# A change to a kernel

A Trainium2 kernel in Tile. Each change is traced through the code before it is run; then its result is given, and at the end why.

## The inputs

From the reference program:

~~~python
D_MODEL = 1024
BATCH = 1
SEQ = 512
DEPTH = 1
HEAD_DIM = 64
NSA_HEADS = 8
NSA_KV_GROUPS = 2
NSA_HPG = NSA_HEADS // NSA_KV_GROUPS
RWKV_HEADS = 8
D_NSA = NSA_HEADS * HEAD_DIM
D_RWKV = RWKV_HEADS * HEAD_DIM
D_MIX = D_NSA + D_RWKV
D_KV = NSA_KV_GROUPS * HEAD_DIM
CMP_BLOCK = 32
CMP_STRIDE = 16
CMP_HIDDEN = 128
SEL_BLOCK = 64
SEL_TOPN = 16
WINDOW = 512
Q_BLOCK = 128
N_BUCKETS = 32
MAX_DISTANCE = 128
LORA_W = 64
LORA_A = 64
LORA_G = 128
D_FF = 2816
CONV_W = 3
NORM_EPS = 1e-6
GN_EPS = 64e-5
NEG_INF = -1e30
FORCE_SCORE = 1e9
NSA_SPLITS = (D_NSA, D_KV, D_KV, D_KV, D_KV, D_KV, D_KV, 3 * NSA_HEADS)
RWKV_SPLITS = (D_RWKV, D_RWKV, D_RWKV, LORA_W, LORA_A, LORA_G)
D_NSA_IN = sum(NSA_SPLITS)
D_RWKV_IN = sum(RWKV_SPLITS)
D_IN = D_NSA_IN + D_RWKV_IN
kernel_name = 'hymba_nsa_rwkv7_convffn'
_first_inputs = setup_inputs
_narrow_inputs = setup_inputs
~~~

The reference program's inputs, by name, type and shape:

~~~text
x: float32 [1, 512, 1024]
norm1_g: float32 [1, 1024]
w_in: float32 [1, 1024, 3096]
q_norm_g: float32 [1, 64]
k_norm_g: float32 [1, 3, 64]
cmp_pos: float32 [1, 2, 32, 64]
cmp_w1: float32 [1, 2, 2048, 128]
cmp_b1: float32 [1, 2, 128]
cmp_w2: float32 [1, 2, 128, 64]
cmp_b2: float32 [1, 2, 64]
rel_bias: float32 [32, 8]
rwkv_mu: float32 [1, 1792]
w0: float32 [1, 512]
w2: float32 [1, 64, 512]
a0: float32 [1, 512]
a2: float32 [1, 64, 512]
g2: float32 [1, 128, 512]
k_k: float32 [1, 512]
k_a: float32 [1, 512]
r_k: float32 [1, 8, 64]
ln_x_w: float32 [1, 512]
ln_x_b: float32 [1, 512]
w_out: float32 [1, 1024, 1024]
norm2_g: float32 [1, 1024]
ffn_up: float32 [1, 1024, 5632]
conv_w: float32 [1, 3, 5632]
conv_b: float32 [1, 5632]
ffn_down: float32 [1, 2816, 1024]
~~~

## The kernel

This version passes the check below. Parts that the changes do not touch are left out, as marked.

~~~python
import base64
import math
import zlib
from contextlib import ExitStack
import numpy as np
import concourse.bass as bass
import concourse.tile as tile
from concourse import mybir
from concourse._compat import with_exitstack
F32 = mybir.dt.float32
F32R = mybir.dt.float32r
AF = mybir.ActivationFunctionType
ALU = mybir.AluOpType
AX = mybir.AxisListType
T = 512
# ... lines 16 to 20 left out
for _n, _w in (("n1g", 8), ("n2g", 8), ("mu", 14), ("w0", 4), ("a0", 4), ("kk", 4), ("ka", 4), ("rk", 4),
               ("lnw", 4), ("lnb", 4), ("qg", 1), ("kg", 3), ("cb", 44), ("cw", 132)):
    FV[_n] = (_o, _w)
    _o += _w
# ... lines 25 to 31 stand in the diff
ORDER = [('nsa_take',),
         ('krv', 0),
         ('lora',),
# ... lines 35 to 39 left out
         ('nsa', 2, ('rw', 'py', 'ot', 'rp')),
# ... lines 41 to 49 left out
         ('nsa', 0, ('mm', 'ot', 'rp', 'rw')),
         ('nsa', 1, ('mm', 'rp', 'ot', 'rp')),
         ('norm',),
         ('v', 3),
         ('prep', 3),
# ... lines 55 to 64 stand in the diff
         ('key', 1, 0),
         ('query', 2),
         ('score', 1),
         ('attend', 0),
         ('key', 0, 1),
# ... lines 70 to 76 stand in the diff
         ('attend', 3),
         ('attend', 4),
         ('comp', 1),
# ... lines 80 to 102 left out
_TURNS = (
# ... lines 104 to 175 left out
    "a(n~fLy?x!;1mF2I_E&A=lyp76D;}~V^v-cT`F-ryJ6eyu)U8pbp!V;IqIQSAv@<+^w7y_g*0T#L|MHekd^EZGbx@tJio<n^HBV8%>O6UF<X$DK>"
    "gy1viZ5~gF8ZqOf|c`os(UIRIOD&IbzMCJ?vmd)s`FV13gagA$b%=iRq}nd&wj<z>|hRVXKZdW=e^uBz+do2tV+M4NhAr}`pp^EuH&)v#WD0kZ=X"
    "XxQCOyTeY#;UnQ87BfP44nDl^8Zf~hu>l`cQKeDG|ig8zQi%P8_M6z5-F=XfvlpZe|5rnXyC@ZPqgj|I<PH<SDvsj5_N8}O=)rpk^ZE!M$31K+^2"
    "l;lhu_qA>CK38*#>w=rL0K4yQYFGCLPJEu6*8R3q9PMMDXE|JC4Rg=7w2fam25UZi&uV$eR*Pf0p0{b*1O?62`=!+6?s-l_#Bs!TvU6l1>4A8rvA"
    "?@`zGGXp3byJ58!KbQRhz56e;O%qj3$@uGa2O*D3J>`fLioCuPP4~_|Nv;8z^qwa2;k#L+dL6@7pTY!j*8&)UAoRSXzdsSwWogb8)}a|KxSwu{wX"
    "|B4?5R>}$L^Z`?>6IjPEKvCGY5PHpm^#7w6n-sso1-TEE25tmt8;GXaF@hf}4Nn7K0k@!z?T5YK<s}RpFYh!=O9>(Qv+|p90ASH2KQ)xdfE3aD-d"
    "y%o9RC{Vc#8aG#=W8p#DwJRHAf6YVkX`b~Zk=v>WS4%72#KKD3f@wQBO?hiE1d+-yyGbT4-!c+zs~f>d>Jp>G>7Gk<#Ta-<>Mk_gxtY!$%5Og8lT"
    "9s3@5J7rT&+{eIki5(SN>Ho2tH+j@O7M<i;b*u0!Q-tEf@(@0`(I;)v@uadeTNG~hjXPY$S~y~J_PYcJ`vrlmv;b6%^Y?nhPIhiSSO-F31agL~iR"
    "GONz^C%70q<Ljyi_5&lu#lcoqg)Pj+xTmUXu|AgH%&nM|l<)9QHrp%eW+~-Ukr78(z0C}B>xM2;ujw`IrLJ#Yw!*rIPUP_agY&TNNqJIaW^OGp=g"
    "#&&#pjk%N7*P#?*F_-9T5<`Ul92FU=<||T-|kw=A6Y7RLO*X9S;-dIJ5g}U?X*;X7}H59;%1Tt%(Ouw=yH>#BLSbt!50+0i5CB>Fjvz6H7lGO<Yx"
    "<uG95r)|OKiP!)fBwdh)En!~;I=2o-+mm&XP5a;Lxe1vxXF;7}yJK>%1f~U?=IN}}gKEP6IssRb`G;=JT=c$<AL|bjC|3wRJp{=wz3Ea+ozfuV2Y"
    "M57_s_-SfV-NL_2J0pRJhx(XS8rNhZ-!5Q>u-Je?Yi5C?CyPic4;XshT!SPS)UWU>(q>lQ|h#MGTq>l7l-w*CQ`T0K@Dpr){LG8by}ghrPY9k-bV"
    "lZw7<MyrRtt{&s$3!kysO}dt1Y;g1fF6|K;M<Dcb)7F~bMV")
# ... lines 189 to 195 stand in the diff
    def new(self, ap, tag):
        self.tag[ap.tensor.name] = tag
        return ap
    def release(self, turns):
        turns = range(len(self.held)) if turns is None else turns
        assert sorted(turns) == list(range(len(self.held)))
        with self.tc.manual_schedule():
            for i in turns:
                self.held[i]()
        self.held = None
class _Eng:
    def __init__(self, eng, order, other=None):
        self._e, self._o, self._x = eng, order, other
# ... lines 209 to 218 left out
def hymba_kernel(ctx: ExitStack, tc: tile.TileContext, xT, wst, wf, wtA, wtB, wtC, fv, la, g2, relb, pos, cw1, cb1, cw2, cb2,
                 wout, fup, fdn, cc, bo, eye, oh, outT, tap=None, upto=99):
    nc = tc.nc
    order = _Order(tc)
    S, PE, SP = (_Eng(e, order) for e in (nc.scalar, nc.tensor, nc.sync))
    V, G = _Eng(nc.vector, order, nc.gpsimd), _Eng(nc.gpsimd, order, nc.vector)
    if tap is None:
        tap = lambda name, ap: None
    P = ctx.enter_context(tc.tile_pool(name="P", bufs=1))
    ps = ctx.enter_context(tc.tile_pool(name="ps", bufs=1, space=bass.MemoryType.PSUM))
    dram = ctx.enter_context(tc.tile_pool(name="dram", bufs=1, space=bass.MemoryType.DRAM))
    NH, NB2, NS = 35, 24, 8
    def T(shape, dt, tag, name, bufs):
        return order.new(P.tile(shape, dt, tag=tag, name=name, bufs=bufs), tag)
    def H(name, dt=F32):
        return T([128, 1024], dt, "H", name, NH)
    def t2(name, tag="t2"):
        return T([128, 528], F32, "w", name, NB2)
    def zz(name):
        return t2(name, "zz")
    def sm(name, n, tag="sm"):
        return T([128, 64], F32, "sm", name, NS)[:, :n]
    def PS(tag):
        return order.new(ps.tile([128, 512], F32, tag="ps", name=tag, bufs=8), "ps")
# ... lines 243 to 248 left out
        S.copy(out=hi[:, :n], in_=raw[:, :n])
# ... lines 250 to 259 left out
        PE.matmul(out, wh, xh, start=first, stop=False)
        PE.matmul(out, wh, xl, start=False, stop=False)
        PE.matmul(out, wl, xh, start=False, stop=last)
# ... lines 263 to 266 left out
    zcol = const([128, 1], F32, "zcol")
    S.activation(out=zcol, in_=wu[:, 0:1], func=AF.Identity)
    pwu = PS("wu")
    for _ in range(10):
        PE.matmul(pwu[:, 0:128], wu, wu, start=True, stop=True)
    def fvc(name, i=0, rows=slice(0, 128)):
        o, w = FV[name]
        return fvt[rows, o + i:o + i + 1]
# ... lines 275 to 278 left out
    SP.dma_start(cct, cc)
    def ccs(name):
        o, w = CC[name]
# ... lines 282 to 291 stand in the diff
    V.tensor_scalar(out=omm, in0=fvs("mu"), scalar1=-1.0, scalar2=1.0, op0=ALU.mult, op1=ALU.add)
    hka, omka, hw0, ha0 = (const([128, 4], F32, n) for n in ("hka", "omka", "hw0", "ha0"))
    for dst, n in ((hka, "ka"), (hw0, "w0"), (ha0, "a0")):
        V.tensor_scalar(out=dst, in0=fvs(n), scalar1=0.5, scalar2=None, op0=ALU.mult)
    V.tensor_scalar(out=omka, in0=hka, scalar1=-1.0, scalar2=1.0, op0=ALU.mult, op1=ALU.add)
    rstd = const([128, 4], F32, "rstd")
    rstdB = const([128, 512], F32, "rstdB")
    lat = T([128, 512], F32, "w", "lat", NB2)
    SP.dma_start(lat, la)
    LH = [T([128, 512], F32R, "w", n, NB2) for n in ("LHw", "LHa")]
    LL = T([128, 512], F32R, "w", "LL", NB2)
    TX = [T([128, 512], F32R, "w", n, NB2) for n in ("TXw", "TXa")]
    lrow = slice(0, 64), slice(64, 128)
# ... lines 305 to 307 left out
        V.tensor_tensor(out=LL[lrow[i]], in0=lat[lrow[i]], in1=LH[i][lrow[i]].bitcast(F32), op=ALU.subtract)
    g2t = T([128, 512], F32, "w", "g2t", NB2)
    SP.dma_start(g2t, g2)
    wcs = const([128, 4, 16], F32, "wcs")
    gates = const([128, 4, 8, 3], F32, "gates")
    SG = T([128, 512], F32, "w", "SG", NB2)
    def on(*op):
        return G if op in POOL else V
    def bc(ap, shape):
        return ap.broadcast_to(shape)
    def rstd_bcast(ss_sb, rs, rsB, tag):
        pst = PS(tag)
        for tt in range(4):
            PE.matmul(pst[:, tt:tt + 1], ss_sb[:, tt * 128:(tt + 1) * 128], ones, start=True, stop=True)
        V.tensor_scalar(out=rs, in0=pst[:, 0:4], scalar1=1.0 / 1024, scalar2=1e-6, op0=ALU.mult, op1=ALU.add)
        G.tensor_tensor(out=rs, in0=rs, in1=mhalf[:, 0:4], op=ALU.pow)
# ... lines 324 to 326 left out
        for tt in range(4):
# ... lines 328 to 331 left out
    X = []
    ssq = rstdB
    for kt in range(8):
# ... lines 335 to 341 left out
        S.activation(out=xh, in_=xr, func=AF.Identity, scale=fvc("n1g", kt))
        V.scalar_tensor_tensor(out=xl, in0=xr, scalar=fvc("n1g", kt), in1=xh.bitcast(F32), op0=ALU.mult,
                               op1=ALU.subtract)
        if kt == 0:
            S.activation(out=ssq, in_=xr, func=AF.Square)
        else:
            sq = t2("sq")[:, 0:512]
            S.activation(out=sq, in_=xr, func=AF.Square)
            G.tensor_tensor(out=ssq, in0=ssq, in1=sq, op=ALU.add)
        for half in range(2):
# ... lines 352 to 364 left out
    def shift_mix(f, out):
        p = proj_f(f)
        z = zz("z")
        V.tensor_tensor(out=z[:, 1:513], in0=p, in1=rstdB, op=ALU.mult)
        G.memset(z[:, 0:1], 0.0)
        zp = zz("zp")
        S.activation(out=zp[:, 0:512], in_=z[:, 0:512], func=AF.Copy, scale=fvc("mu", f))
# ... lines 372 to 374 left out
            b = b.rearrange("p (x y) -> p x y", y=out.shape[2])
        V.scalar_tensor_tensor(out=out, in0=a, scalar=omm[:, f:f + 1], in1=b, op0=ALU.mult, op1=ALU.add)
# ... lines 377 to 383 stand in the diff
        o.K, o.R = kr[:, 0:512], kr[:, 512:1024]
        shift_mix(2 + 3 * j, o.K)
        shift_mix(3 + 3 * j, o.R)
    def vproj(j):
        o = JJ[j]
        o.VV = H("VV")
        o.VVv = o.VV.rearrange("p (c s t) -> p c s t", c=16, s=2)
        G.memset(o.VVv[:, :, 0, :], 0.0)
# ... lines 392 to 407 stand in the diff
        lora2(pw, 0, j)
        sgw = t2("sgw")[:, 0:512]
        S.activation(out=sgw, in_=pw, func=AF.Tanh, scale=0.5, bias=hw0[:, j:j + 1])
        V.tensor_scalar(out=sgw, in0=sgw, scalar1=0.5, scalar2=0.5, op0=ALU.mult, op1=ALU.add)
        pa = PS("rp")
        lora2(pa, 1, j)
        a = t2("a")[:, 0:512]
        S.activation(out=a, in_=pa, func=AF.Tanh, scale=0.5, bias=ha0[:, j:j + 1])
        V.tensor_tensor_scan(out=sgw, data0=reset, data1=sgw, initial=0.0, op0=ALU.mult, op1=ALU.add)
        W = t2("W")
        Wv = W.rearrange(c16, c=16)
        G.memset(Wv[:, :, 0:1], 1.0)
        S.activation(out=Wv[:, :, 1:33], in_=sgw.rearrange(c16, c=16), func=AF.Exp, scale=-DEC)
        iW = t2("iW")[:, 0:512]
        S.activation(out=iW, in_=sgw, func=AF.Exp, scale=DEC)
        iW3 = iW.rearrange(c16, c=16)
        V.tensor_copy(wcs[:, j], Wv[:, :, 32])
        sq = t2("sqk")[:, 0:512]
        S.activation(out=sq, in_=K, func=AF.Square, scale=fvc("kk", j))
        pn = PS("rp")
        for tt in range(4):
            PE.matmul(pn[:, 2 * tt:2 * tt + 2], sq[:, tt * 128:(tt + 1) * 128], sel, start=True, stop=True)
        r8 = sm("r8", 8)
        V.tensor_scalar(out=r8, in0=pn[:, 0:8], scalar1=1e-24, scalar2=None, op0=ALU.max)
        G.tensor_tensor(out=r8, in0=r8, in1=mhalf[:, 0:8], op=ALU.pow)
        rb = t2("rbk")[:, 0:512]
        V.tensor_copy(rb.rearrange("p (h d) -> p h d", d=64),
                      bc(r8.rearrange("p (h o) -> p h o", o=1), [128, 8, 64]))
        pb = PS("rp")
        for tt in range(4):
            PE.transpose(out=pb[:, tt * 128:(tt + 1) * 128], in_=rb[:, tt * 128:(tt + 1) * 128], identity=ident)
        kkn = t2("kkn")[:, 0:512]
        V.scalar_tensor_tensor(out=kkn, in0=K, scalar=fvc("kk", j), in1=pb, op0=ALU.mult, op1=ALU.mult)
# ... lines 441 to 447 stand in the diff
                               op1=ALU.mult)
# ... lines 449 to 455 stand in the diff
        V.tensor_tensor(out=rl, in0=R, in1=rh.bitcast(F32), op=ALU.subtract)
        pbn = PS("rp")
        PE.matmul(pbn, bones, rh, start=True, stop=False)
        PE.matmul(pbn, bones, rl, start=False, stop=True)
        V.tensor_tensor(out=gr.bv[:, jj].rearrange(c16, c=16), in0=pbn.rearrange(c16, c=16), in1=VVv[:, :, 1, :],
                        op=ALU.mult)
        pt = PS("rp")
        for tt in range(4):
            PE.transpose(out=pt[:, tt * 128:(tt + 1) * 128], in_=Af[:, tt * 128:(tt + 1) * 128], identity=ident)
        S.copy(out=gr.At[:, jj], in_=pt.rearrange("p (a k) -> p a k", a=4))
        for half in range(2):
            pt = PS("rp")
# ... lines 468 to 474 stand in the diff
                            in0=BK[:, half * 512:half * 512 + 512].rearrange("p (c x) -> p c x", c=8),
                            in1=bc(Wv[:, 8 * half:8 * half + 8, 32:33], [128, 8, 64]), op=ALU.mult)
            pt = PS("rp")
# ... lines 478 to 497 stand in the diff
        Zd = dram.tile([2, 2, 16, 32, 32], F32, name=f"Zd{g}")
        Uh, Zh = H("U"), H("Z")
        for o in js:
            JJ[o].XT = H("XT").rearrange("p (h a x) -> p h a x", h=2, a=4)
        Ub = Uh.rearrange("p (s t) -> p s t", s=32)
        Zb, tmp = (Zh[:, i * 512:i * 512 + 512].rearrange("p (s t) -> p s t", s=16) for i in range(2))
# ... lines 504 to 510 stand in the diff
                p0 = 64 * par + 32 * c2
                SP.dma_start(Ub[p0:p0 + 32], Ld[c2].rearrange("s x t -> x s t"))
        for par in range(2):
# ... lines 514 to 529 stand in the diff
            V.tensor_tensor(out=tv, in0=bc(Zb[:, 0:r, jj:jj + 1], [128, r, n]),
                            in1=bc(Ub[:, jj:jj + 1, jj + 1:32], [128, r, n]), op=ALU.mult)
            V.tensor_tensor(out=Zb[:, 0:r, jj + 1:32], in0=Zb[:, 0:r, jj + 1:32], in1=tv, op=ALU.add)
        for par in range(2):
            SP.dma_start(Zd.rearrange("c j x (s e) t -> e (c j x) s t", e=2)[par], Zb[64 * par:64 * par + 64])
        for jj in range(2):
            o = JJ[js[jj]]
            xv = o.XT.rearrange("p h a x -> p (h a) x")
# ... lines 538 to 543 stand in the diff
            for tt in range(4):
# ... lines 545 to 652 stand in the diff
    post = const([128, 32], F32, "post")
    S.dma_start(post, pos)
    zt = zz("zt")[:, 0:512]
    G.memset(zt, 0.0)
# ... lines 657 to 661 left out
    def compress(kv):
        x2 = H("X2").rearrange("p (g t) -> p g t", g=2)
        p = proj_f(14 + kv)
        kz = zz("kz")[:, 0:512]
        V.tensor_tensor(out=kz, in0=p, in1=rstdB, op=ALU.mult)
# ... lines 667 to 679 left out
    def cmp_mlp():
# ... lines 681 to 690 left out
        c2 = t2("c2")
# ... lines 692 to 697 left out
        V.tensor_tensor(out=hx, in0=pc[:, 0:128], in1=cb1t, op=ALU.add)
        V.tensor_tensor(out=hu, in0=hx, in1=hx, op=ALU.mult)
        V.tensor_scalar(out=hu, in0=hu, scalar1=0.044715, scalar2=1.0, op0=ALU.mult, op1=ALU.add)
        V.tensor_tensor(out=hu, in0=hu, in1=hx, op=ALU.mult)
        S.activation(out=hu, in_=hu, func=AF.Tanh, scale=math.sqrt(2.0 / math.pi))
        V.scalar_tensor_tensor(out=hx, in0=hu, scalar=1.0, in1=hx, op0=ALU.add, op1=ALU.mult)
        V.tensor_scalar(out=hx, in0=hx, scalar1=0.5, scalar2=None, op0=ALU.mult)
        pt = PS("ot")
        PE.transpose(out=pt[:, 0:128], in_=hx, identity=ident)
        S.copy(out=hT, in_=pt[:, 0:128])
# ... lines 708 to 712 left out
        V.tensor_tensor(out=kcv, in0=pc2[0:64, 0:128], in1=cb2t, op=ALU.add)
        for kv in range(2):
            cmp_out(kv, kcv[:, kv * 64:kv * 64 + 64])
    def cmp_out(kv, kc):
        if kv == 0:
            sq, ss = sm("sqc", 64)[0:64], sm("ssc", 1)[0:64]
# ... lines 719 to 724 left out
            pt = PS("ot")
            PE.transpose(out=pt[:, 0:64], in_=kd.rearrange("p u d -> p (u d)"), identity=ident[0:64, 0:64])
            pv = pt[:, 0:64].rearrange("p (g c) -> p g c", g=2)
# ... lines 728 to 752 left out
    def nsa(ci, tags):
# ... lines 754 to 762 left out
        for tt in range(4):
# ... lines 764 to 766 left out
            sq = zz("sqn")
# ... lines 768 to 782 left out
            else:
                for br, a in ((0, 0), (1, 256)):
                    pv = p[:, a:a + 128].rearrange("p (g d) -> p g d", g=2)
# ... lines 786 to 791 left out
            V.tensor_reduce(out=ssq4[:, tt, o:o + nh], in_=sq[:, 0:nh * 64].rearrange("p (h d) -> p h d", d=64),
                            axis=AX.X, op=ALU.add)
    def nsa_norm():
        V.tensor_scalar(out=rq, in0=ssq4, scalar1=1.0 / 64, scalar2=1e-6, op0=ALU.mult, op1=ALU.add)
        for tt in range(4):
            G.tensor_tensor(out=rq[:, tt], in0=rq[:, tt], in1=mhalf[:, 0:12], op=ALU.pow)
        V.tensor_scalar(out=rq[:, :, 0:8], in0=rq[:, :, 0:8], scalar1=0.125, scalar2=None, op0=ALU.mult)
# ... lines 799 to 818 left out
    def keys(br, g):
        kd = zz("kdup")[:, 0:512].rearrange("p (a u d) -> p a u d", a=4, u=2)
        i = 8 + 2 * br + g
        G.tensor_tensor(out=kd, in0=bc(ksw[:, :, br, g * 64:g * 64 + 64].rearrange("p a (u d) -> p a u d", u=1),
                                       [128, 4, 2, 64]),
                        in1=bc(rq[:, :, i:i + 1].rearrange("p a (u d) -> p a u d", u=1), [128, 4, 2, 64]),
                        op=ALU.mult)
        pt = PS("rp")
        for tt in range(4):
            PE.transpose(out=pt[:, tt * 128:(tt + 1) * 128], in_=kd[:, tt].rearrange("p u d -> p (u d)"),
                         identity=ident)
        k2_ = H("K2", F32R).rearrange("p (z s) -> p z s", z=2)
        K2[br][g] = k2_
        S.activation(out=k2_[:, 0], in_=pt, func=AF.Identity, scale=fvc("kg", 1 + br))
        V.scalar_tensor_tensor(out=k2_[:, 1], in0=pt, scalar=fvc("kg", 1 + br), in1=k2_[:, 0].bitcast(F32),
                               op0=ALU.mult, op1=ALU.subtract)
    def queries(hp):
        q2_ = H("Q2", F32R).rearrange("p (h t) -> p h t", h=2)
        Q2[hp] = q2_
        for th in range(2):
# ... lines 839 to 844 left out
            pt = PS("rp")
# ... lines 846 to 855 left out
    def comp(g):
# ... lines 857 to 859 left out
        for h4 in range(4):
# ... lines 861 to 865 left out
        V.tensor_tensor(out=Lt, in0=pc, in1=BC[0][:, g], op=ALU.add)
        pt = PS("rp")
# ... lines 868 to 873 left out
        V.tensor_reduce(out=m16, in_=ptv, axis=AX.X, op=ALU.max)
        V.tensor_tensor(out=Lv, in0=ptv, in1=bc(m16.rearrange("p (h o) -> p h o", o=1), [128, 16, 32]), op=ALU.subtract)
        S.activation(out=L, in_=L, func=AF.Exp)
        V.tensor_reduce(out=z16, in_=Lv, axis=AX.X, op=ALU.add)
        V.reciprocal(out=z16, in_=z16)
        z44 = z16.rearrange("p (a h) -> p a h", a=4)
        V.tensor_tensor(out=z44, in0=z44, in1=gates[:, :, 4 * g:4 * g + 4, 0], op=ALU.mult)
        V.tensor_tensor(out=z16[:, 0:4], in0=z16[:, 0:4], in1=bc(ccs("row"), [128, 4]), op=ALU.mult)
        on("pc", g).tensor_tensor(out=Lv, in0=Lv, in1=bc(z16.rearrange("p (h o) -> p h o", o=1), [128, 16, 32]),
                                  op=ALU.mult)
        pt = PS("rp")
        for qb in range(4):
            PE.transpose(out=pt[:, qb * 128:(qb + 1) * 128], in_=L[:, qb * 128:(qb + 1) * 128], identity=ident)
        S.copy(out=Pc[0][:, g], in_=pt)
        V.tensor_tensor(out=Pc[1][:, g], in0=pt, in1=Pc[0][:, g].bitcast(F32), op=ALU.subtract)
    def back(ap, n):
        return bass.AP(tensor=ap.tensor, offset=ap[:, n - 1:n].offset, ap=[ap.ap[0], [-1, n]])
    MNh, MNl, bias = [None] * 2, [None] * 2, [None] * 8
# ... lines 892 to 901 left out
        for h4 in range(4):
# ... lines 903 to 914 left out
        V.tensor_scalar(out=st[:, 4:8], in0=st[:, 0:4], scalar1=-1.0, scalar2=None, op0=ALU.mult)
        for h4 in range(4):
            S.activation(out=Es[h4], in_=Es[h4], func=AF.Exp, bias=st[:, 4 + h4:5 + h4], accum_out=st[:, 8 + h4:9 + h4])
        V.reciprocal(out=st[:, 0:4], in_=st[:, 8:12])
        V.tensor_tensor(out=st[:, 0:4], in0=st[:, 0:4], in1=gates[:, qb, 4 * g:4 * g + 4, 1 + br], op=ALU.mult)
        hn = 1 if n == 384 else 512 // n
        for h4 in range(0, 4, hn):
# ... lines 922 to 926 left out
    def values(g, qb, br, Es, ot):
        for kb in range(qb + 1):
            pt = PS("rp")
# ... lines 930 to 942 left out
        for h2 in range(2):
# ... lines 944 to 946 left out
        S.copy(out=MNh[g][:, :, qsl], in_=of)
        V.tensor_tensor(out=MNl[g][:, :, qsl], in0=of, in1=MNh[g][:, :, qsl].bitcast(F32), op=ALU.subtract)
# ... lines 949 to 967 left out
        S.activation(out=TH[0:64], in_=TH[0:64], func=AF.Tanh)
# ... lines 969 to 975 left out
        PE.matmul(out, LL[lrow[i], c], TX[i][lrow[i]], start=False, stop=True)
    def gate():
        shift_mix(1, SG)
        S.activation(out=SG, in_=SG, func=AF.Tanh, scale=0.5)
        V.tensor_scalar(out=SG, in0=SG, scalar1=0.5, scalar2=0.5, op0=ALU.mult, op1=ALU.add)
# ... lines 981 to 995 left out
    for m in range(8):
# ... lines 997 to 1005 left out
        V.tensor_tensor(out=x1[:, c], in0=p, in1=xr, op=ALU.add)
        S.activation(out=hh[:, c], in_=x1[:, c], func=AF.Identity, scale=fvc("n2g", m))
        V.scalar_tensor_tensor(out=hl[:, c], in0=x1[:, c], scalar=fvc("n2g", m), in1=hh[:, c].bitcast(F32),
                               op0=ALU.mult, op1=ALU.subtract)
        if m == 0:
            S.activation(out=ssq, in_=x1[:, c], func=AF.Square)
        else:
            sq = t2("sq2")[:, 0:512]
            S.activation(out=sq, in_=x1[:, c], func=AF.Square)
            G.tensor_tensor(out=ssq, in0=ssq, in1=sq, op=ALU.add)
        X1.append(x1[:, c])
        H2.append((hh[:, c], hl[:, c]))
# ... lines 1018 to 1024 stand in the diff
        for half in range(2):
            f = half * 22 + j
            p = PS(("mm", "rp", "rw")[j % 3])
            for kt, hi, lo in wtiles(fup[f], 0, 8):
                mm3(p, hi, lo, H2[kt][0], H2[kt][1], kt == 0, kt == 7)
            z = t2("zf")
            G.memset(z[:, 0:2], 0.0)
            V.tensor_tensor(out=z[:, 2:514], in0=p, in1=rstdB, op=ALU.mult)
            u = t2("uf")[:, 0:512]
            S.activation(out=u, in_=z[:, 2:514], func=AF.Identity, scale=fvc("cw", 3 * f + 2), bias=fvc("cb", f))
            V.scalar_tensor_tensor(out=u, in0=z[:, 1:513], scalar=fvc("cw", 3 * f + 1), in1=u, op0=ALU.mult, op1=ALU.add)
            V.scalar_tensor_tensor(out=u, in0=z[:, 0:512], scalar=fvc("cw", 3 * f), in1=u, op0=ALU.mult, op1=ALU.add)
            us.append(u)
        S.activation(out=us[1], in_=us[1], func=AF.Silu)
        V.tensor_tensor(out=us[0], in0=us[0], in1=us[1], op=ALU.mult)
        a = H("act", F32R)
        ah, al = a[:, 0:512], a[:, 512:1024]
        S.copy(out=ah, in_=us[0])
        V.tensor_tensor(out=al, in0=us[0], in1=ah.bitcast(F32), op=ALU.subtract)
        acts.append((ah, al))
    KG = ((0, 8), (8, 16), (16, 22))
    for mp in range(4):
        ms = (2 * mp, 2 * mp + 1)
        pq = {m: PS(("mm", "rp", "rw")[mp % 3]) for m in ms}
        seq = [(m, kg) for kg in KG for m in ms] if mp < 3 else [(m, kg) for m in ms for kg in KG]
        for m, (k0, k1) in seq:
            for k, hi, lo in wtiles(fdn[m], k0, k1):
                mm3(pq[m], hi, lo, acts[k][0], acts[k][1], k == 0, k == 21)
            if k1 == 22:
                n = 256 if m == 7 else 512
                for c in range(0, 512, n):
                    y = t2("y")[:, 0:n]
# ... lines 1057 to 1063 stand in the diff
    nf = np.maximum(n, 1).astype(np.float32)
    large = 16 + (np.log(nf / np.float32(16)) / np.float32(math.log(128 / 16)) * np.float32(16)).astype(np.int32)
    large = np.minimum(large, 31)
    return np.where(n < 16, n, large)
def _consts():
    if _CONST:
        return _CONST
    f = np.float32
    p = np.arange(128)
    cc = np.zeros((128, NCC), f)
    def put(name, a):
        o, w = CC[name]
        cc[:, o:o + w] = a
# ... lines 1077 to 1089 stand in the diff
    put("row", (p >= 31)[:, None])
    oh = np.zeros((33, NB), f)
    for i in range(NB):
        d = i - 527
        oh[_bucket(np.array(d)) if d >= 0 else 32, i] = 1.0
    _CONST.update(cc=cc, bo=bo, eye=np.concatenate([np.eye(32, dtype=f)[0::2], np.eye(32, dtype=f)[1::2]]).reshape(1, 1024), oh=oh)
    return _CONST
def _layout(I):
    c = np.ascontiguousarray
    def kt(w):
        return w.reshape(w.shape[0] // 128, 128, -1).transpose(1, 0, 2)
    def cols(v):
        return v.reshape(-1, 128).T
# ... lines 1103 to 1119 left out
    def put(name, a):
        o, n = FV[name]
        fv[:, o:o + n] = a
# ... lines 1123 to 1165 left out
~~~

## The check

Each version is built for the chip and then run in the instruction-level simulator with its race detector on. The run must end, and the outputs must be finite and agree with the reference within bounds. A version can fail by a data race, a semaphore race, a deadlock, NaN or inf, wrong values, a read of memory that it has not written, or a refusal by the build. The simulator fills memory that was never written with NaN and refuses most reads of bytes that still belong to an earlier tile. Tile gives a tile its slot at its first write; tiles of one tag take their slots in the order in which the code first writes them, while other ready work may be reordered; a deadlock over slots is found when the kernel is built. The race detector takes semaphore waits and drains, with what follows from them, as order. Queue order serves between TensorE's matmuls and transposes, except in the row-tile case below; on another engine it does not order a compute instruction's write after an earlier compute instruction's read, whatever the distance. It also counts as data races, when nothing orders them, two engines on one PSUM bank and 32-partition quadrant, reads included; two matmuls from different row tiles of one tiling mode into one bank and quadrant; and two Pool instructions in which different Q7 cores both read or both write the same 16 partitions, the cores being counted from each operand's start partition. A wait on an engine's compute instruction covers its earlier compute instructions. Most reads of SBUF or PSUM bytes last written under another tensor's name are refused, padding included.

## Change 1, to the kernel above

~~~diff
--- before.py
+++ after.py
@@ -25,7 +25,7 @@
 NFV = _o
 CC = {}
 _o = 0
-for _n, _w in (("ident", 128), ("mask", 128), ("reset", 512), ("sel", 2), ("ones", 1), ("row", 1)):
+for _n, _w in (("ident", 128), ("mask", 64), ("reset", 512), ("sel", 2), ("ones", 1), ("row", 1)):
     CC[_n] = (_o, _w)
     _o += _w
 NCC = _o
@@ -55,10 +55,11 @@
          ('pos',),
          ('query', 1),
          ('query', 0),
-         ('chain', 0),
+         ('chain',),
          ('key', 0, 0),
          ('query', 3),
          ('inv', 1),
+         ('chain',),
          ('key', 1, 1),
          ('comp', 0),
          ('score', 0),
@@ -70,7 +71,6 @@
          ('score', 2),
          ('attend', 1),
          ('score', 3),
-         ('chain', 1),
          ('attend', 2),
          ('score', 4),
          ('score', 5),
@@ -189,7 +189,7 @@
 TURNS = np.frombuffer(zlib.decompress(base64.b85decode(_TURNS)), np.int16)
 TURNS = (TURNS + np.arange(len(TURNS))).tolist()
 FULL = True
-SWAP = {2051, 3596, 2580, 1048, 25, 3611, 28, 540, 3105, 36, 3629, 2607, 48, 3123, 1592, 570, 2621, 3647, 2113, 2114, 2115, 2116, 2117, 2118, 1607, 1096, 585, 2120, 2121, 2123, 2124, 2125, 2631, 2128, 2129, 2130, 2131, 2132, 2133, 2134, 2135, 2136, 2137, 2138, 91, 2139, 2140, 2141, 2142, 2143, 2144, 2145, 2146, 1124, 2147, 2148, 615, 2149, 2150, 1130, 2152, 2153, 2154, 1134, 2155, 1136, 2161, 2669, 1139, 2164, 2165, 2166, 2167, 120, 1656, 2168, 123, 2169, 2170, 2171, 2172, 2173, 2174, 3211, 3213, 1678, 3214, 1684, 149, 152, 2676, 673, 1188, 178, 181, 2745, 2747, 2749, 193, 1734, 2248, 3277, 207, 210, 722, 723, 724, 1236, 727, 1240, 2771, 1759, 3296, 3297, 2278, 236, 239, 752, 1776, 2287, 251, 1791, 1792, 2823, 1800, 784, 1297, 2321, 1818, 1312, 1826, 299, 2860, 1327, 820, 3381, 1342, 2879, 2880, 1864, 2380, 1357, 2902, 345, 347, 350, 2399, 1889, 2401, 867, 868, 869, 3431, 1898, 1387, 1899, 878, 880, 884, 885, 886, 887, 1402, 891, 3452, 895, 896, 897, 898, 900, 1935, 912, 914, 915, 916, 918, 919, 2969, 925, 926, 927, 928, 1445, 2477, 1460, 3008, 3142, 1475, 3524, 979, 3027, 3028, 3539, 2007, 2008, 476, 1505, 994, 3047, 3560, 1013, 3575, 3068, 510, 2559}
+SWAP = set()
 class _Order:
     def __init__(self, tc):
         self.tc, self.tag, self.held = tc, {}, []
@@ -282,10 +282,9 @@
         return cct[:, o:o + w]
     ident, ones, sel, reset = ccs("ident"), ccs("ones"), ccs("sel"), ccs("reset")
     bones = const([128, 128], F32R, "bones")
-    braw = T([128, 128], F32, "sw", "braw", 2)
+    braw = t2("braw")[:, 0:128]
     SP.dma_start(braw, bo)
     S.copy(out=bones, in_=braw)
-    maskv = ccs("mask").rearrange("p (ar x) -> p ar x", ar=2)
     mhalf = const([128, 16], F32, "mhalf")
     G.memset(mhalf, -0.5)
     omm = const([128, 14], F32, "omm")
@@ -377,7 +376,8 @@
     class J:
         pass
     JJ, GG = [J() for _ in range(4)], [J() for _ in range(2)]
-    c16 = "p (c t) -> p c t"
+    c16, q8 = "p (c t) -> p c t", "p (q c t) -> p q c t"
+    UV = []
     def krv(j):
         o = JJ[j]
         kr = H("KR")
@@ -392,16 +392,17 @@
         shift_mix(4 + 3 * j, o.VVv[:, :, 1, :])
     def prep(j):
         o, gr, jj = JJ[j], GG[j // 2], j % 2
+        if j == 0:
+            UV[:] = [H("UV").rearrange("p (e j k) -> p e j k", e=2, j=4) for _ in range(4)]
         if jj == 0:
-            gr.UV = [H("UV").rearrange("p (c j k) -> p c j k", c=4, j=2) for _ in range(2)]
             gr.At = H("At").rearrange("p (j a k) -> p j a k", j=2, a=4)
-            gr.AV = H("AV").rearrange("p (a j k) -> p a j k", a=4, j=2)
-            gr.Sb = H("Sb").rearrange("p (c j x) -> p c j x", c=4, j=2)
             gr.bv = H("bv").rearrange("p (j t) -> p j t", j=2)
-        o.AR = H("AR").rearrange("p (c a t) -> p c a t", c=16, a=2)
+        AR = H("AR")
+        o.AR = AR.rearrange("p (c x) -> p c x", c=16)
+        o.ARa = bass.AP(tensor=AR.tensor, offset=AR.offset, ap=[AR.ap[0], [128, 8], [96, 2], [1, 32]])
+        o.ARr = AR.rearrange("p (q x) -> p q x", q=8)[:, :, 32:96].rearrange("p q (c t) -> p q c t", c=2)
         o.BKt = H("BKt").rearrange("p (c k) -> p c k", c=8)
-        o.Ma = H("Ma").rearrange("p (h c x) -> p h c x", h=2, c=8)
-        o.Mr = H("Mr").rearrange("p (h c x) -> p h c x", h=2, c=8)
+        o.M = H("M").rearrange("p (h c x) -> p h c x", h=2, c=8)
         BK = H("BK")
         K, R, VV, VVv = o.K, o.R, o.VV, o.VVv
         pw = PS("rp")
@@ -441,7 +442,7 @@
         Af = t2("Af")[:, 0:512]
         V.scalar_tensor_tensor(out=Af.rearrange(c16, c=16), in0=kkn.rearrange(c16, c=16), scalar=-1.0,
                                in1=Wv[:, :, 0:32], op0=ALU.mult, op1=ALU.mult)
-        S.copy(out=o.AR[:, :, 0, :], in_=Af.rearrange(c16, c=16))
+        S.copy(out=o.ARa, in_=Af.rearrange(q8, q=8, c=2))
         V.scalar_tensor_tensor(out=kkn, in0=a, scalar=1.0, in1=kkn, op0=ALU.add, op1=ALU.mult)
         BKv = BK.rearrange("p (c s t) -> p c s t", c=16, s=2)
         V.scalar_tensor_tensor(out=BKv[:, :, 0, :], in0=kkn.rearrange(c16, c=16), scalar=0.5, in1=iW3, op0=ALU.mult,
@@ -449,7 +450,8 @@
         S.activation(out=a, in_=a, func=AF.Identity, scale=hka[:, j:j + 1], bias=omka[:, j:j + 1])
         on("ka", j).tensor_tensor(out=K, in0=K, in1=a, op=ALU.mult)
         on("k", j).tensor_tensor(out=BKv[:, :, 1, :], in0=K.rearrange(c16, c=16), in1=iW3, op=ALU.mult)
-        on("r", j).tensor_tensor(out=o.AR[:, :, 1, :], in0=R.rearrange(c16, c=16), in1=Wv[:, :, 1:33], op=ALU.mult)
+        on("r", j).tensor_tensor(out=o.ARr, in0=R.rearrange(q8, q=8, c=2),
+                                 in1=Wv[:, :, 1:33].rearrange("p (q c) t -> p q c t", c=2), op=ALU.mult)
         V.scalar_tensor_tensor(out=R, in0=R, scalar=fvc("rk", j), in1=K, op0=ALU.mult, op1=ALU.mult)
         rh, rl = T([128, 512], F32R, "w", "rh", NB2), T([128, 512], F32R, "w", "rl", NB2)
         S.copy(out=rh, in_=R)
@@ -468,7 +470,9 @@
             for q in range(4):
                 PE.transpose(out=pt[:, q * 128:(q + 1) * 128],
                              in_=VV[:, half * 512 + q * 128:half * 512 + q * 128 + 128], identity=ident)
-            S.copy(out=gr.UV[half][:, :, jj], in_=pt.rearrange("p (a k) -> p a k", a=4))
+            for u in range(2):
+                S.copy(out=UV[2 * half + u][:, :, j],
+                       in_=pt[:, u * 256:u * 256 + 256].rearrange("p (a k) -> p a k", a=2))
         for half in range(2):
             src = t2("BKh")[:, 0:512]
             on("bkh", j, half).tensor_tensor(out=src.rearrange("p (c x) -> p c x", c=8),
@@ -478,20 +482,18 @@
             for q in range(4):
                 PE.transpose(out=pt[:, q * 128:(q + 1) * 128], in_=src[:, q * 128:(q + 1) * 128], identity=ident)
             S.copy(out=o.BKt[:, half * 4:half * 4 + 4], in_=pt.rearrange("p (a k) -> p a k", a=4))
-        for half in range(2):
-            pis = [PS("rp") for _ in range(2)]
-            for q in range(4):
-                cp = 4 * half + q
+        pis = [PS("rp") for _ in range(2)]
+        for cp in range(8):
+            for c2 in range(2):
                 for h2 in range(2):
                     rows = slice(64 * h2, 64 * h2 + 64)
-                    PE.matmul(pis[h2][:, q * 128:(q + 1) * 128].rearrange("p (a c t) -> p a c t", a=2, c=2),
-                              BK[rows, cp * 128:(cp + 1) * 128],
-                              o.AR[rows, 2 * cp:2 * cp + 2].rearrange("p c a t -> p a c t"), start=True, stop=True)
-            for h2 in range(2):
-                piv = pis[h2].rearrange("p (q a x) -> p a q x", q=4, a=2)
-                for ar, M in ((0, o.Ma), (1, o.Mr)):
-                    V.tensor_tensor(out=M[:, h2, 4 * half:4 * half + 4], in0=piv[:, ar],
-                                    in1=bc(maskv[:, ar:ar + 1], [128, 4, 64]), op=ALU.mult)
+                    c = slice(cp * 128 + c2 * 64, cp * 128 + c2 * 64 + 64)
+                    PE.matmul(pis[h2][64 * c2:64 * c2 + 64, cp * 64:cp * 64 + 64], BK[rows, c], AR[rows, c],
+                              start=True, stop=True)
+        for h2 in range(2):
+            V.tensor_tensor(out=o.M[:, h2], in0=pis[h2].rearrange("p (c x) -> p c x", c=8),
+                            in1=bc(ccs("mask").rearrange("p (o x) -> p o x", o=1), [128, 8, 64]), op=ALU.mult)
+    AVh = []
     def inverse(g):
         js, gr = (2 * g, 2 * g + 1), GG[g]
         Ld = dram.tile([2, 32, 32, 32], F32, name=f"Ld{g}")
@@ -504,7 +506,7 @@
         for c2 in range(2):
             for jj in range(2):
                 SP.dma_start(Ld[c2].rearrange("s (j x) t -> s j x t", j=2)[:, jj],
-                             JJ[js[jj]].Ma[64 * c2:64 * c2 + 32, :, :, 32 * c2:32 * c2 + 32].rearrange(
+                             JJ[js[jj]].M[64 * c2:64 * c2 + 32, :, :, 32 * c2:32 * c2 + 32].rearrange(
                                  "p h c t -> p (h c) t"))
         for par in range(2):
             for c2 in range(2):
@@ -514,16 +516,18 @@
             SP.dma_start(Zh[64 * par:64 * par + 64, 0:512], eye[:, par * 512:par * 512 + 512].broadcast_to([64, 512]))
         for j in js:
             G.memset(JJ[j].XT, 0.0)
+        AV = H("AVi").rearrange("p (j a k) -> p j a k", j=2, a=4)
         for jj in range(2):
             o = JJ[js[jj]]
             pav = PS("rw")
-            for tt in range(4):
+            for cp in range(8):
                 for h2 in range(2):
-                    for e in range(2):
-                        cp = 2 * tt + e
-                        PE.matmul(pav[64 * e:64 * e + 64, tt * 128 + h2 * 64:tt * 128 + h2 * 64 + 64], o.Ma[:, h2, cp],
-                                  gr.UV[cp // 4][:, cp % 4, jj, h2 * 64:h2 * 64 + 64], start=True, stop=True)
-            S.copy(out=gr.AV[:, :, jj], in_=pav.rearrange("p (a x) -> p a x", a=4))
+                    for c2 in range(2):
+                        r, q = slice(64 * c2, 64 * c2 + 64), 64 * (cp % 2) + 32 * c2
+                        PE.matmul(pav[q:q + 32, cp // 2 * 128 + h2 * 64:cp // 2 * 128 + h2 * 64 + 64],
+                                  o.M[r, h2, cp, 32 * c2:32 * c2 + 32],
+                                  UV[cp // 2][r, cp % 2, js[jj], h2 * 64:h2 * 64 + 64], start=True, stop=True)
+            S.copy(out=AV[:, jj], in_=pav.rearrange("p (a x) -> p a x", a=4))
         for jj in range(31):
             r, n = jj // 2 + 1, 31 - jj
             tv = tmp[:, 0:r, 0:n]
@@ -538,6 +542,8 @@
             for c4 in range(4):
                 src = Zd[c4 % 2, jj].rearrange("(x e) s t -> e s x t", e=2)[c4 // 2]
                 SP.dma_start(xv[32 * c4:32 * c4 + 32, :, 32 * c4:32 * c4 + 32], src)
+        if not AVh:
+            AVh[:] = [H("AV").rearrange("p (c j v) -> p c j v", c=4, j=4) for _ in range(2)]
         for jj in range(2):
             o = JJ[js[jj]]
             pg = PS("rw")
@@ -545,108 +551,108 @@
                 for h2 in range(2):
                     PE.matmul(pg[64 * h2:64 * h2 + 64, tt * 128:(tt + 1) * 128],
                               gr.At[:, jj, tt, h2 * 64:h2 * 64 + 64], o.XT[:, h2, tt], start=True, stop=True)
-            S.copy(out=o.AR[:, :, 0, :], in_=pg.rearrange(c16, c=16))
+            S.copy(out=o.ARa, in_=pg.rearrange(q8, q=8, c=2))
             pg = PS("rw")
-            for tt in range(4):
+            for cp in range(8):
                 for h2 in range(2):
-                    PE.matmul(pg[:, tt * 128 + h2 * 64:tt * 128 + h2 * 64 + 64], o.XT[:, h2, tt],
-                              gr.AV[:, tt, jj, h2 * 64:h2 * 64 + 64], start=True, stop=True)
-            S.copy(out=gr.AV[:, :, jj], in_=pg.rearrange("p (a x) -> p a x", a=4))
-        G.memset(gr.Sb, 0.0)
-    def chain(g):
-        js, gr = (2 * g, 2 * g + 1), GG[g]
-        oo = [JJ[j] for j in js]
-        gr.MRh, gr.MRl = (H(n, F32R).rearrange("p (j t) -> p j t", j=2) for n in ("MRh", "MRl"))
-        for t in (gr.MRh, gr.MRl):
-            V.tensor_copy(t[:, 0, 0:1], zcol)
-        h4, w2 = "p (h v) -> p h v", "p (j v) -> p j v"
-        py = None
-        def step(c):
+                    PE.matmul(pg[64 * h2:64 * h2 + 64, cp * 64:cp * 64 + 64],
+                              o.XT[:, h2, cp // 2, cp % 2 * 64:cp % 2 * 64 + 64],
+                              AV[:, jj, cp // 2, h2 * 64:h2 * 64 + 64], start=True, stop=True)
+            for u in range(2):
+                S.copy(out=AVh[u][:, :, js[jj]], in_=pg[:, u * 256:u * 256 + 256].rearrange("p (c v) -> p c v", c=4))
+    def chain():
+        j4, w2 = "p (j v) -> p j v", "p (j v) -> p j v"
+        for gr in GG:
+            gr.MRh, gr.MRl = (H(n, F32R).rearrange("p (j t) -> p j t", j=2) for n in ("MRh", "MRl"))
+            for t in (gr.MRh, gr.MRl):
+                V.tensor_copy(t[:, 0, 0:1], zcol)
+        ring = H("S").rearrange("p (i j v) -> p i j v", i=4, j=4)
+        uy, Y = {}, None
+        def head(c):
             cp, c2 = c // 2, c % 2
-            r4 = slice(32 * (c % 4), 32 * (c % 4) + 32)
-            r2 = slice(64 * c2, 64 * c2 + 64)
-            ru = slice(64 * c2, 64 * c2 + 32)
-            cur, nxt = c % 4, (c + 1) % 4
-            uv = gr.UV[cp // 4][:, cp % 4]
+            uy[c] = p = PS("rw")
             if c:
-                pu = PS("rw")
-                for jj in range(2):
-                    PE.matmul(pu[r4, jj * 128:(jj + 1) * 128], oo[jj].AR[:, c, 0, :], gr.Sb[:, cur, jj],
-                              start=True, stop=True)
-                V.tensor_tensor(out=uv[ru], in0=pu[r4, 0:256].rearrange(w2, j=2), in1=gr.AV[r4, c // 4], op=ALU.add)
+                for j in range(4):
+                    for h2 in range(2):
+                        r = slice(64 * h2, 64 * h2 + 64)
+                        PE.matmul(p[r, j * 64:j * 64 + 64], JJ[j].AR[r, c], ring[r, c % 2, j], start=(j == 0), stop=True,
+                                  skip_group_check=True)
+            for h2 in range(2):
+                r = slice(64 * h2 + 32 * c2, 64 * h2 + 32 * c2 + 32)
+                out = UV[cp // 2][64 * c2:64 * c2 + 32, cp % 2, :, h2 * 64:h2 * 64 + 64]
+                av = AVh[cp // 4][r, cp % 4]
+                if c:
+                    V.tensor_tensor(out=out, in0=p[r, 0:256].rearrange(j4, j=4), in1=av, op=ALU.add)
+                else:
+                    V.tensor_copy(out, av)
+        def tail(c):
+            cp, c2, p = c // 2, c % 2, uy[c]
+            r = slice(64 * c2, 64 * c2 + 64)
+            if c:
+                G.tensor_tensor(out=ring[:, 2 + c % 2], in0=ring[:, c % 2], in1=bc(wcs[:, :, c:c + 1], [128, 4, 64]), op=ALU.mult)
+            for j in range(4):
+                for h2 in range(2):
+                    PE.matmul(p[64 * h2:64 * h2 + 64, 256 + j * 64:256 + j * 64 + 64], JJ[j].BKt[r, cp, h2 * 64:h2 * 64 + 64],
+                              UV[cp // 2][r, cp % 2, j, h2 * 64:h2 * 64 + 64], start=(c == 0 and j == 0), stop=True,
+                              skip_group_check=True)
+            pv, nxt = p[:, 256:512].rearrange(j4, j=4), ring[:, (c + 1) % 2]
+            if c:
+                V.tensor_tensor(out=nxt, in0=ring[:, 2 + c % 2], in1=pv, op=ALU.add)
             else:
-                V.tensor_copy(uv[ru], gr.AV[r4, 0])
-            if c == 15:
-                return
-            sw = T([128, 128], F32, "sw", "sw", 2)
+                V.tensor_copy(nxt, pv)
+        def y(c):
+            cp, c2, p = c // 2, c % 2, uy.pop(c)
+            r = slice(64 * c2, 64 * c2 + 64)
+            for j in range(4):
+                for h2 in range(2):
+                    PE.matmul(p[64 * h2:64 * h2 + 64, j * 64:j * 64 + 64], JJ[j].M[r, h2, cp],
+                              UV[cp // 2][r, cp % 2, j, h2 * 64:h2 * 64 + 64], start=False, stop=True, skip_group_check=True)
+            Yv = Y[32 * (c % 4):32 * (c % 4) + 32, 0:512].rearrange("p (j h v) -> p j h v", j=4, h=2)
+            for h2 in range(2):
+                r = slice(64 * h2 + 32 * (1 - c2), 64 * h2 + 32 * (1 - c2) + 32)
+                S.copy(out=Yv[:, :, h2], in_=p[r, 0:256].rearrange(j4, j=4))
+        def norm(yc, tt):
+            ycv = yc.rearrange("p (h v) -> p h v", h=8)
+            m8, v8 = sm("m8", 8, "smg"), sm("v8", 8, "smg")
+            V.tensor_reduce(out=m8, in_=ycv, axis=AX.X, op=ALU.add)
+            V.tensor_scalar(out=m8, in0=m8, scalar1=-1.0 / 64, scalar2=None, op0=ALU.mult)
+            V.tensor_tensor(out=ycv, in0=ycv, in1=bc(m8.rearrange("p (h o) -> p h o", o=1), [128, 8, 64]), op=ALU.add)
+            sq = t2("ysq")[:, 0:512]
+            S.activation(out=sq, in_=yc, func=AF.Square)
+            V.tensor_reduce(out=v8, in_=sq.rearrange("p (h v) -> p h v", h=8), axis=AX.X, op=ALU.add)
+            V.tensor_scalar(out=v8, in0=v8, scalar1=1.0 / 64, scalar2=64e-5, op0=ALU.mult, op1=ALU.add)
+            G.tensor_tensor(out=v8, in0=v8, in1=mhalf[:, 0:8], op=ALU.pow)
+            on("ys", tt).tensor_tensor(out=ycv, in0=ycv, in1=bc(v8.rearrange("p (h o) -> p h o", o=1), [128, 8, 64]), op=ALU.mult)
+            pt, pq = PS("py"), PS("py")
+            tsl = slice(tt * 128, (tt + 1) * 128)
+            for j in range(4):
+                PE.transpose(out=pt[:, j * 128:(j + 1) * 128], in_=yc[:, j * 128:(j + 1) * 128], identity=ident)
+            for j in range(4):
+                PE.matmul(pq[:, j * 128:(j + 1) * 128], g2t[:, j * 128:(j + 1) * 128], SG[:, tsl], start=True, stop=True)
+            y1 = t2("yn")[:, 0:512].rearrange("p (j t) -> p j t", j=4)
+            for j in range(4):
+                S.activation(out=y1[:, j], in_=pt[:, j * 128:(j + 1) * 128], func=AF.Identity, scale=fvc("lnw", j),
+                             bias=fvc("lnb", j))
+            for g in range(2):
+                on("bv", g).tensor_tensor(out=y1[:, 2 * g:2 * g + 2], in0=y1[:, 2 * g:2 * g + 2], in1=GG[g].bv[:, :, tsl],
+                                          op=ALU.add)
+            V.tensor_tensor(out=y1, in0=y1, in1=pq.rearrange("p (j t) -> p j t", j=4), op=ALU.mult)
+            for g in range(2):
+                S.copy(out=GG[g].MRh[:, :, tsl], in_=y1[:, 2 * g:2 * g + 2])
+                on("mrl", g).tensor_tensor(out=GG[g].MRl[:, :, tsl], in0=y1[:, 2 * g:2 * g + 2],
+                                           in1=GG[g].MRh[:, :, tsl].bitcast(F32), op=ALU.subtract)
+        for c in range(16):
+            head(c)
             if c:
-                for h2 in range(2):
-                    rr = slice(64 * h2, 64 * h2 + 64)
-                    G.tensor_tensor(out=sw[rr, 0:128].rearrange(w2, j=2), in0=gr.Sb[rr, cur, :, rr],
-                                    in1=bc(wcs[rr, 2 * g:2 * g + 2, c:c + 1], [64, 2, 64]), op=ALU.mult)
-            pd = PS("rw")
-            for jj in range(2):
-                PE.matmul(pd[:, jj * 128:(jj + 1) * 128], oo[jj].BKt[r2, cp], uv[r2, jj], start=True, stop=True)
-            pdv = pd[:, 0:256].rearrange(w2, j=2)
-            for h2 in range(2):
-                rr = slice(64 * h2, 64 * h2 + 64)
-                if c:
-                    V.tensor_tensor(out=gr.Sb[rr, nxt, :, rr], in0=sw[rr, 0:128].rearrange(w2, j=2),
-                                    in1=pdv[rr, :, rr], op=ALU.add)
-                else:
-                    V.tensor_copy(gr.Sb[rr, nxt, :, rr], pdv[rr, :, rr])
-        def y(py, cp):
-            e = cp % 2
-            for h in range(4):
-                PE.matmul(py[64 * e:64 * e + 64, h * 64:(h + 1) * 64], oo[h // 2].Mr[:, h % 2, cp],
-                          gr.UV[cp // 4][:, cp % 4, h // 2, (h % 2) * 64:(h % 2) * 64 + 64], start=(h == 0), stop=False,
-                          skip_group_check=True)
-            for c in (2 * cp, 2 * cp + 1):
-                if c == 0:
-                    continue
-                r4 = slice(32 * (c % 4), 32 * (c % 4) + 32)
-                for jj in range(2):
-                    PE.matmul(py[r4, jj * 128:(jj + 1) * 128], oo[jj].AR[:, c, 1, :], gr.Sb[:, c % 4, jj],
-                              start=False, stop=True, skip_group_check=True)
-        def norm(py, tt):
-            yv = py[:, 0:256].rearrange(h4, h=4)
-            m8, v8 = sm("m8", 4, "smg"), sm("v8", 4, "smg")
-            V.tensor_reduce(out=m8, in_=yv, axis=AX.X, op=ALU.add)
-            V.tensor_scalar(out=m8, in0=m8, scalar1=-1.0 / 64, scalar2=None, op0=ALU.mult)
-            yb = t2("yb", "t2g")
-            yc, sq = yb[:, 0:256], yb[:, 256:512]
-            ycv = yc.rearrange(h4, h=4)
-            V.tensor_tensor(out=ycv, in0=yv, in1=bc(m8.rearrange("p (h o) -> p h o", o=1), [128, 4, 64]), op=ALU.add)
-            for h in range(4):
-                S.activation(out=sq[:, h * 64:(h + 1) * 64], in_=ycv[:, h], func=AF.Square, accum_out=v8[:, h:h + 1])
-            V.tensor_scalar(out=v8, in0=v8, scalar1=1.0 / 64, scalar2=64e-5, op0=ALU.mult, op1=ALU.add)
-            G.tensor_tensor(out=v8, in0=v8, in1=mhalf[:, 0:4], op=ALU.pow)
-            V.tensor_tensor(out=ycv, in0=ycv, in1=bc(v8.rearrange("p (h o) -> p h o", o=1), [128, 4, 64]), op=ALU.mult)
-            pt = py
-            tsl = slice(tt * 128, (tt + 1) * 128)
-            for jj in range(2):
-                PE.transpose(out=pt[:, jj * 128:(jj + 1) * 128], in_=yc[:, jj * 128:(jj + 1) * 128], identity=ident)
-            for jj in range(2):
-                j = js[jj]
-                PE.matmul(pt[:, 256 + jj * 128:256 + (jj + 1) * 128], g2t[:, j * 128:(j + 1) * 128], SG[:, tsl],
-                          start=True, stop=True)
-            y1 = t2("yn", "t2g")[:, 0:256].rearrange(w2, j=2)
-            for jj in range(2):
-                S.activation(out=y1[:, jj], in_=pt[:, jj * 128:(jj + 1) * 128], func=AF.Identity,
-                             scale=fvc("lnw", js[jj]), bias=fvc("lnb", js[jj]))
-            on("bv", g).tensor_tensor(out=y1, in0=y1, in1=gr.bv[:, :, tsl], op=ALU.add)
-            V.tensor_tensor(out=y1, in0=y1, in1=pt[:, 256:512].rearrange(w2, j=2), op=ALU.mult)
-            S.copy(out=gr.MRh[:, :, tsl], in_=y1)
-            on("mrl", g).tensor_tensor(out=gr.MRl[:, :, tsl], in0=y1, in1=gr.MRh[:, :, tsl].bitcast(F32), op=ALU.subtract)
-        for cp in range(8):
-            step(2 * cp)
-            step(2 * cp + 1)
-            if cp % 2 == 0:
-                if cp:
-                    norm(py, cp // 2 - 1)
-                py = PS("py")
-            y(py, cp)
-        norm(py, 3)
+                if c % 4 == 1:
+                    Y = t2("Y")[:, 0:512]
+                y(c - 1)
+                if c % 4 == 0:
+                    norm(Y, c // 4 - 1)
+            if c < 15:
+                tail(c)
+        y(15)
+        norm(Y, 3)
     Vc = const([128, 2, 4, 128], F32R, "Vc")
     K2c = const([128, 608], F32R, "K2c")
     K2v = K2c[:, 96:608].rearrange("p (g z c) -> p g z c", g=2, z=2)[:, :, :, 0:32]
@@ -1018,7 +1024,7 @@
     rstd2 = const([128, 4], F32, "rstd2")
     rstd_bcast(ssq, rstd2, rstdB, "py")
     if not FULL:
-        order.release(TURNS)
+        order.release(None)
     acts = []
     for j in range(22):
         us = []
@@ -1057,7 +1063,7 @@
                     V.tensor_tensor(out=y, in0=pq[m][:, c:c + n], in1=X1[m][:, c:c + n], op=ALU.add)
                     SP.dma_start(outT[:, m, c:c + n], y)
     if FULL:
-        order.release(TURNS)
+        order.release(None)
 _CONST = {}
 def _bucket(d):
     n = np.maximum(d, 0)
@@ -1077,13 +1083,11 @@
     put("ident", np.eye(128))
     bo = (p[:, None] // 64 == p[None] // 64).astype(f)
     c2, bk, s = p // 64, (p // 32) % 2, p % 32
-    m = np.zeros((128, 2, 2, 32), f)
-    for ar in range(2):
-        for c in range(2):
-            t = np.arange(32)
-            ok = (s[:, None] < t[None]) if ar == 0 else (s[:, None] <= t[None])
-            m[:, ar, c] = ok & (c2[:, None] == c)
-    put("mask", m.reshape(128, 128))
+    m = np.zeros((128, 2, 32), f)
+    t = np.arange(32)
+    for z in range(2):
+        m[:, z] = np.where((c2 == z)[:, None], s[:, None] < t[None], s[:, None] <= t[None])
+    put("mask", m.reshape(128, 64))
     put("reset", (np.arange(512) % 32 != 0)[None])
     put("sel", p[:, None] // 64 == np.arange(2)[None])
     put("ones", 1.0)
~~~

### Trace

1. Hunks in order.
 - CC: the "mask" width goes from 128 to 64, so `NCC` shrinks by 64.
 - ORDER: `('chain', 0)` becomes `('chain',)`. A second `('chain',)` is added after `('inv', 1)`, and `('chain', 1)` goes.
 - `SWAP` is emptied.
 - `braw` moves to tag "w".
 - `c16` gains `q8`; a list `UV` appears.
 - prep: four shared UV tiles; AR with interleaved views `ARa` and `ARr`; one `M` for `Ma`/`Mr`; UV copies per quarter; score matmuls per 64-row chunk into two banks.
 - inverse: reads `M`, adds tile `AVi` and shared `AVh`, and splits the pav and pg matmuls.
 - chain: rewritten without an argument, over all four j, with a `ring` tile and one bank per chunk.
 - Both releases take `None`.
 - `_consts`: 64-wide mask.

2. Layout of AR. `[[128, 8], [96, 2], [1, 32]]` puts the a-part of chunk 2q at offset 128q and of chunk 2q+1 at 128q+96. `ARr` takes offsets 32..95 of each 128, split into two chunks. So an even chunk is [a, r] and an odd one [r, a]: a sits at column 32*c2. Every column of the 1024 is covered. The mask gives the strict form where `c2 == z`, the same position. These agree.

3. prep matmuls. For cp=0, c2=0, h2=0: operand rows 0..63, output `pis[0][0:64, 0:64]`. For h2=1: rows 64..127 into `pis[1]`. Do two row tiles meet in one bank? No: row tile h2 writes only bank `pis[h2]`, at cp=0 and at cp=7 alike. The evacuation reads one PSUM input and the broadcast mask in SBUF, which is legal for VectorE.

4. inverse, pav. Output partition q = 64*(cp%2) + 32*c2 and operand rows 64*c2. For cp=0 the starts are 0 and 32; for cp=1 they are 64 and 96; cp=7 repeats cp=1. Each quadrant hears one row tile only, and the 32-wide output starts on a quadrant. The second product uses all 128 rows with 64 output columns, so no differing row tile arises. `S.copy(out=AVh[u][:, :, js[jj]], ...)` writes, for g=0, only slots j=0 and j=1 of the two AVh tiles; for g=1, slots 2 and 3. This is the only printed writer of AVh.

5. chain's bank. For c≥1 the head clears with `start=(j == 0)` once per h2, which by the Trainium skill's PSUM page clears the whole 2 KiB bank on the quadrants written, here 0-1 and 2-3 separately. The later j find clear bits and overwrite; the tail's columns 256..511 find clear bits too. `y` with start=False adds onto columns 0..255. For c=0 there is no head; the tail's `start=(c == 0 and j == 0)` clears the bank, and `y(0)` overwrites. For c=15 there is no tail and `y(15)` adds onto the head. The accumulation is consistent.

6. Row tiles in that bank. The head's row tile h2 writes quadrants 2*h2 and 2*h2+1, while the tail's row tile c2 writes both halves. Can the tail overlap the head? The tail's matmul reads `UV[...][r, cp % 2, j, h2 * 64:...]`, written by the VectorE add which reads all four j of the head's output in that half. That data dependency goes matmul, add, matmul through semaphores, so the different row tiles are ordered. `y(c)` has row tile c2, the same as the tail; for c=15 it hangs on the add directly. No conflict remains.

7. ring. At c=0 `V.tensor_copy(nxt, pv)` fills slot 1. At c=1 the head reads slot 1 (`c % 2`), Pool writes slot 3, and the add writes slot 0. At c=14 the head reads slot 0 and the add writes slot 1, which c=15 reads. Every slot has a writer before its first read.

8. norm. `Y` is taken at c%4==1, before `y(c-1)`, so chunks 0..3 fill partitions 0, 32, 64 and 96 of one tile; `norm` follows `y(3)` at c=4, and the last group follows `y(15)`. Columns 0..511 are complete by then.

9. ORDER. Which AVh slots exist when chain is first called? The printed list reads `('query', 0)`, `('chain',)`, `('key', 0, 0)`, `('query', 3)`, `('inv', 1)`, `('chain',)`. The first call stands before `('inv', 1)`. The function has no argument, no guard and no yield: `for c in range(16)` runs in full on each call. The dispatch lines are left out, but an entry without arguments names the whole body.

10. Following the first call. The old `chain(0)` at that place read `gr.Sb`, which the old inverse(0) made, so inverse(0) runs earlier, among unseen entries. prep(3) stands just above and prep(2) must also precede `('inv', 1)`, with no such entry between; so UV, AR, M and BKt of all j exist. AVh exists from inverse(0), hence the `if not AVh` guard has fired and no list index fails. At c=0: `av = AVh[cp // 4][r, cp % 4]`, that is AVh[0][0:32, 0], taking j=0..3. Then `V.tensor_copy(out, av)` reads 4*64 values, of which j=2 and j=3 (128 per partition) have never been written under this tile's name.

11. Could something fill them? There is no memset on AVh; the removed `G.memset(gr.Sb, 0.0)` touched another tile. Tile makes this read wait for recorded earlier writes, and the writes for slots 2 and 3 are issued later, in inverse(1). `release(None)` keeps code order: `turns = range(len(self.held))`. So the first chain reads either fresh NaN bytes or bytes of a previous H tile. Either way the read is of unwritten memory, on every schedule.

12. Does the build stop sooner? The H demand compared with before: Mr (4), AV (2 tiles at one per group) and Sb (2) go, AVh (2) and ring (1) come, plus a transient AVi; the first call's MR tiles are last used inside it and free afterwards. That is not above the old demand as far as it shows; the full total cannot be formed. Each PSUM tile in chain is short lived: two uy, pt and pq make four of eight. No reason for a refusal or a slot cycle appears in the printed lines.

13. Weighing. Layout, accumulation and row tiles hold up. The certain fault is the first `('chain',)` before `('inv', 1)`: AVh slots j=2,3 are read with no writer before them, and this is met at the first copy of `head(0)`, before any NaN can reach an output. The forecast is a refused read of unwritten or foreign bytes.

Verdict before the run: it reads memory that it has not written, or goes out of bounds (chance of passing: 4 in 100).

### Result

The version read memory that it had not written, or went out of bounds.

~~~text
RuntimeError: Attempt to read data for sbuf tensor AV_350 (id: 246) accessed memory that's potentially conflicting with
  - VV_251 (line 232, id: 170)
~~~

## Trying a fix

Steps 9 to 11 found this fault. The refused tensor `AV_350` is an `AVh` tile, and `VV_251` is the earlier H tile whose bytes still lie in slots j=2 and j=3. The repair here is to leave one `('chain',)`, the one after `('inv', 1)`; a memset would only hide the missing values.

~~~diff
--- before.py
+++ after.py
@@ -56,5 +56,4 @@
          ('query', 1),
          ('query', 0),
-         ('chain',),
          ('key', 0, 0),
          ('query', 3),
~~~

With one call after `('inv', 1)`, both inverses have filled all four j of `AVh` before `head(0)` reads them, and `UV` is updated once only. The failing version was already built with its second chain at this place and the same tiles held across `('inv', 1)`, so removing a call should bring no slot deadlock. The remaining risk is a fault later in the rewritten chain, which the early stop hid: a race or a wrong value. Chance of passing: 84 in 100.

The patched version passed the check.

The run confirms that one `('chain',)` after `('inv', 1)` passes, also for the rewritten chain that the early stop had hidden; the patched version was not run on a chip. The patch cures the fault by removing the pass that came too early, adds no wait, and keeps the merged chain. It gives up only work placed between the two inverses. No second place to mend shows. That each entry runs the whole body rests on left-out dispatch lines.

## Why change 1 failed

The deciding rule is the check's: most reads of SBUF or PSUM bytes last written under another tensor's name are refused, this copy's included. Before the change, `chain(g)` took its AV from its own group's `gr.AV`, which `inverse(g)` fills whole, and `('chain', 1)` stood well after `('inv', 1)`.

A chip would be harmed too, by the code (not run). The first chain writes all four j's u rows of UV, which came from the zeroed half of VV. Then inverse(1)'s `pav` contracts all 64 rows of `UV[cp // 2][r, cp % 2, js[jj], ...]`, so AV for j=2 and 3 comes out wrong, and the second chain uses it.

The trace in hindsight. Steps 9 to 11 decided it. Step 10 has false words: "read `gr.Sb`, which the old inverse(0) made". The tile was declared in prep, by `gr.Sb = H("Sb")`; inverse(0) zeroed it with `G.memset(gr.Sb, 0.0)`. The order inferred from it is unaffected.

The first result settles step 11's choice between fresh bytes and an old tile's: they were an old tile's. It also settles step 12's doubt about a refusal, since the build went through. The pass of the patched version bears out steps 2 to 8 as far as the check reaches. Step 10's place for prep(2) and inverse(0), and step 9's dispatch, rested on left-out lines. The overwriting of UV before inverse(1) went unnoticed.

To carry over. When per-group work is merged into one pass over tiles shared by all groups, check each entry of the order list that calls it against the last producer that fills its share of those tiles.
